# A change to a kernel

A Trainium2 kernel in Tile for eight cores. Each change is traced through the code before it is run; then its result is given, and at the end why.

## The inputs

From the reference program:

~~~python
D_MODEL = 2048
BATCH = 1
SEQ = 1024
DEPTH = 1
D_MIX = D_MODEL
D_HGRN = D_MIX // 2
D_GLA = D_MIX - D_HGRN
HGRN_DK = 128
HGRN_HEADS = D_HGRN // HGRN_DK
HGRN_DV = D_HGRN // HGRN_HEADS
GLA_HEADS = 4
GLA_DK_TOTAL = D_GLA // 2
GLA_DK = GLA_DK_TOTAL // GLA_HEADS
GLA_DV = D_GLA // GLA_HEADS
GLA_GATE_RANK = 16
GLA_GATE_TAU = 16.0
PLE_DIM = 256
CHUNK = 64
EPS = 1e-6
IN_SPLITS = [D_HGRN, D_HGRN, D_HGRN, D_HGRN,
             GLA_DK_TOTAL, GLA_DK_TOTAL, D_GLA, D_GLA,
             GLA_GATE_RANK]
D_IN = sum(IN_SPLITS)
kernel_name = "hgrn2_gla_parallel_heads_ple"
_drawn_inputs = setup_float32
def setup_float32(seed: int = 0) -> dict:
    key = jax.random.key(0)
    ks = jax.random.split(key, 16)
    f32 = jnp.float32
    nrm = lambda k, shape, s: (jax.random.normal(k, shape, f32) * s)
    gain = lambda k, shape: 1.0 + 0.02 * jax.random.normal(k, shape, f32)
    return {
        "x": jax.random.normal(ks[0], (BATCH, SEQ, D_MODEL), f32),
        "p": jax.random.normal(ks[1], (DEPTH, BATCH, SEQ, PLE_DIM), f32),
        "norm_mix_w": gain(ks[2], (DEPTH, D_MODEL)),
        "w_in": nrm(ks[3], (DEPTH, D_MODEL, D_IN), D_MODEL ** -0.5),
        "hgrn_lb": nrm(ks[4], (DEPTH + 1, D_HGRN), 0.1),
        "gla_gate_w2": nrm(ks[5], (DEPTH, GLA_GATE_RANK, GLA_DK_TOTAL), GLA_GATE_RANK ** -0.5),
        "gla_gate_b": nrm(ks[6], (DEPTH, GLA_DK_TOTAL), 0.01),
        "hgrn_norm_w": gain(ks[7], (DEPTH, D_HGRN)),
        "gla_norm_w": gain(ks[8], (DEPTH, D_GLA)),
        "w_out": nrm(ks[9], (DEPTH, D_MIX, D_MODEL), D_MIX ** -0.5),
        "ple_proj": nrm(ks[10], (DEPTH, PLE_DIM, D_MODEL), PLE_DIM ** -0.5),
        "ple_norm_w": gain(ks[11], (DEPTH, D_MODEL)),
        "ple_gate_norm_w": gain(ks[12], (DEPTH, D_MODEL)),
        "ple_gate_w": nrm(ks[13], (DEPTH, D_MODEL, D_MODEL), D_MODEL ** -0.5),
        "ple_gate_b": nrm(ks[14], (DEPTH, D_MODEL), 0.01),
        "final_norm_w": gain(ks[15], (D_MODEL,)),
    }
def setup_float32(seed=0):
    import zlib
    import numpy as np
    out = dict(_drawn_inputs(seed))
    spreads = {}
    factors = {'norm_mix_w': 3.28,
     'hgrn_lb': 8.0,
     'gla_gate_b': 30.002,
     'hgrn_norm_w': 86.989,
     'gla_norm_w': 91.462,
     'ple_norm_w': 200.0,
     'ple_gate_norm_w': 64.0,
     'ple_gate_b': 200.0,
     'final_norm_w': 20.712}
    for name, (base, spread) in spreads.items():
        noise = np.random.default_rng([zlib.crc32(name.encode()), seed]).standard_normal(out[name].shape)
        drawn = base * np.exp(spread * noise) if base else spread * noise
        out[name] = __import__('jax').numpy.asarray(drawn.astype(out[name].dtype))
    for name, factor in factors.items():
        out[name] = (out[name] * factor).astype(out[name].dtype)
    return out
def setup_inputs():
    return {k: jnp.asarray(v).astype(jnp.bfloat16) for k, v in setup_float32(0).items()}
~~~

## The kernel

This version passes the check below.

~~~python
from contextlib import ExitStack
import numpy as np
from concourse import bass, mybir
from concourse.libnrt import PhysicalAddress, get_dma_mask_from_physical, logical_to_physical_core_id
from concourse.kernels.custom_comms.operand import DstId, remote_transfer
BF = mybir.dt.bfloat16
F32 = mybir.dt.float32
U16 = mybir.dt.uint16
ACT = mybir.ActivationFunctionType
OP = mybir.AluOpType
AX = mybir.AxisListType
POOL = mybir.EngineType.Pool
SP = mybir.EngineType.SP
DVE = mybir.EngineType.DVE
PEE = mybir.EngineType.PE
ACTE = mybir.EngineType.Activation
RG = [list(range(8))]
D = 2048
KT = 16
EPS = 1e-6
SCALE = 128.0 ** -0.5
LEVELS = (2, 4, 8, 16, 32, 64)
T = 512
def input_shard_spec():
    return {"x": (None, "core_a", None), "p": (None, None, "core_a", None)}
def core_of(arm, r):
    pd = logical_to_physical_core_id(arm.logical - arm.logical % 8 + r, arm.node_id_4, trn_type="TRN2")
    return PhysicalAddress.from_phys(pd), get_dma_mask_from_physical(int(arm) % 128, pd)
def level_masks():
    j = np.arange(128)[:, None]
    i = np.arange(128)[None, :]
    ms = [((j // 2 == i // 2) & (j <= i))]
    for m in (2, 4, 8):
        ms.append(((j // (2 * m) == i // (2 * m)) & (j % (2 * m) < m))[:, (i[0] % (2 * m)) >= m])
    return np.concatenate([m.astype(np.float32) for m in ms], 1)
def halves(t, m):
    v = t.rearrange("p (n two m) -> p n two m", two=2, m=m)
    return v[:, :, 0, :], v[:, :, 1, :]
def kernel(tc, ins, outs):
    nc = tc.nc
    V, S, G, PE = nc.vector, nc.scalar, nc.gpsimd, nc.tensor
    x, out, w_in = ins["x"][0], outs[0][0], ins["w_in"][0]
    with (
        tc.sbuf_pool(name="big", bufs=1) as big,
        tc.sbuf_pool(name="one", bufs=1) as one,
        tc.sbuf_pool(name="two", bufs=2) as two,
        tc.psum_pool(name="pacc", bufs=3) as pacc,
        tc.psum_pool(name="ptp", bufs=2) as ptp,
        tc.psum_pool(name="psc", bufs=3) as psc,
        ExitStack() as order,
    ):
        def acc(shape=(128, 512), dt=F32):
            return pacc.tile(list(shape), dt, name="acc", tag="acc")
        def tps(shape, dt=BF):
            return ptp.tile(list(shape), dt, name="tp", tag="tp")
        def scb(shape=(128, 4, 128), dt=F32):
            return psc.tile(list(shape), dt, name="sc", tag="sc")
        WH, WG, GAT = 0, 32768, 32768 + 25152
        wf, wq, wi, wz = [big.tile([128, KT, 256], BF, name=f"wh{i}", offset=WH + 8192 * i) for i in range(4)]
        gv = big.tile([128, KT, 272], BF, name="gv", offset=WG)
        gkw = big.tile([128, KT, 128], BF, name="gkw", offset=WG + 8704)
        gqw = big.tile([128, KT, 128], BF, name="gqw", offset=WG + 12800)
        gz = big.tile([128, KT, 256], BF, name="gz", offset=WG + 16896)
        xt = [big.tile([128, D], BF, name=f"xt{i}", offset=GAT + 4096 * i) for i in range(4)]
        xs = [big.tile([128, D], BF, name=f"xs{i}", offset=GAT + 16384 + 4096 * i) for i in range(2)]
        idf = big.tile([128, 128], F32, name="idf", offset=GAT + 24576)
        mkf = big.tile([128, 320], F32, name="mkf", offset=GAT + 25088)
        po = big.tile([128, 4, 256], BF, name="po", offset=GAT + 26368)
        rsB = big.tile([128, T], F32, name="rsB", offset=GAT + 28416)
        UT = GAT + 33024
        uT = big.tile([128, KT, T], BF, name="uT", offset=UT)
        def wload(dst, col, n):
            nc.sync.dma_start(out=dst, in_=w_in[:, bass.ds(col, n)].rearrange("(k p) c -> p k c", p=128))
        def xload(i):
            nc.sync.dma_start(out=xt[i][:], in_=x[i * 128:(i + 1) * 128, :])
        ident_d = nc.inline_tensor(np.eye(128, dtype=np.float32), name="ident_f32")
        masks_d = nc.inline_tensor(level_masks(), name="masks_f32")
        nc.scalar.dma_start(out=idf[:], in_=ident_d[:, :])
        xload(0)
        hg = nc.partition_id() % 4
        warm = one.tile([1, 8], F32, name="warm")
        V.memset(warm[:], 0.0)
        ones = one.tile([128, 128], BF, name="ones")
        V.memset(ones[:], 1.0)
        rows = one.tile([16, 2, 128], BF, name="rows")
        w2 = one.tile([16, 128], BF, name="w2")
        def row(i, n, ap):
            nc.sync.dma_start(out=rows[i:i + n, 1, :], in_=ap.rearrange("(a p) -> a p", p=128))
        nc.scalar.dma_start(out=rows[:, 0, :], in_=ins["norm_mix_w"][0].rearrange("(a p) -> a p", p=128))
        S.activation(out=warm[:], in_=warm[:], func=ACT.Silu)
        wload(gv[:, :, 0:256], hg * 256 + 5120, 256)
        nc.sync.dma_start(out=gv[:, :, 256:272], in_=w_in[:, 7168:7184].rearrange("(k p) c -> p k c", p=128))
        xload(1)
        xload(2)
        xload(3)
        wload(wf[:], hg * 256 + 1024, 256)
        for a in range(2):
            row(4 + 2 * a, 2, ins["hgrn_lb"][a, bass.ds(hg * 256, 256)])
        row(8, 2, ins["hgrn_norm_w"][0, bass.ds(hg * 256, 256)])
        row(10, 2, ins["gla_norm_w"][0, bass.ds(hg * 256, 256)])
        row(12, 1, ins["gla_gate_b"][0, bass.ds(hg * 128, 128)])
        row(0, 4, ins["ple_gate_norm_w"][0, bass.ds(hg * 512, 512)])
        nc.sync.dma_start(out=w2[:], in_=ins["gla_gate_w2"][0, :, bass.ds(hg * 128, 128)])
        wload(wq[:], hg * 256, 256)
        wload(gkw[:], hg * 128 + 4608, 128)
        wload(gqw[:], hg * 128 + 4096, 128)
        nc.sync.dma_start(out=mkf[:], in_=masks_d[:, :])
        wload(wi[:], hg * 256 + 2048, 256)
        wload(wz[:], hg * 256 + 3072, 256)
        wload(gz[:], hg * 256 + 6144, 256)
        nc.sync.dma_start(out=po[:], in_=ins["p"][0, 0, :, :].rearrange("(b p) c -> p b c", p=128))
        plw = one.tile([128, 2, 512], BF, name="plw")
        nc.sync.dma_start(out=plw[:], in_=ins["ple_proj"][0, :, bass.ds(hg * 512, 512)].rearrange("(k p) c -> p k c", p=128))
        pnw = one.tile([128, 512], BF, name="pnw")
        nc.sync.dma_start(out=pnw[:], in_=ins["ple_norm_w"][0:1, bass.ds(hg * 512, 512)].to_broadcast((128, 512)))
        mhalf = one.tile([128, 4], F32, name="mhalf")
        G.memset(mhalf[:], -0.5)
        def rsqrt_into(dst, src):
            G.tensor_tensor(out=dst, in0=src, in1=mhalf[:, 0:src.shape[1]], op=OP.pow)
        ident = one.tile([128, 128], BF, name="ident")
        V.tensor_copy(out=ident[:], in_=idf[:])
        prf = one.tile([128, 32], F32, name="prf")
        def params(i, n):
            prp = tps((128, 16))
            PE.transpose(prp[:, 0:n], rows[0:n, i, :], ident[0:n, 0:n])
            V.tensor_copy(out=prf[:, 16 * i:16 * i + n], in_=prp[:, 0:n])
        params(0, 16)
        nmw, pgw, gb1 = prf[:, 0:16], prf[:, 16:20], prf[:, 28:29]
        vH = one.tile([128, 4, 256], BF, name="vH")
        vG = one.tile([128, 4, 256], BF, name="vG")
        sz = one.tile([128, 4, 512], BF, name="sz")
        st = one.tile([128, 4, 4], F32, name="st")
        def token_proj(i, w, c, n):
            ps = acc((128, n))
            for k in range(KT):
                PE.matmul(ps[:], lhsT=uT[:, k, i * 128:(i + 1) * 128], rhs=w[:, k, c:c + n], start=(k == 0), stop=(k == KT - 1))
            return ps
        def u_stat(i):
            s_ = st[:, i, :]
            S.activation(out=xs[i % 2][:], in_=xt[i][:], func=ACT.Square, scale=D ** -0.5, accum_out=s_[:, 0:1])
            G.tensor_scalar(out=s_[:, 2:3], in0=s_[:, 0:1], scalar1=EPS, scalar2=None, op0=OP.add)
            rsqrt_into(s_[:, 3:4], s_[:, 2:3])
        def u_make(i):
            for q2 in range(2):
                tp = scb((128, 8, 128), BF)
                for a in range(8):
                    k = q2 * 8 + a
                    PE.transpose(tp[:, a, :], xt[i][:, k * 128:(k + 1) * 128], ident[:])
                V.tensor_tensor(out=uT[:, q2 * 8:q2 * 8 + 8, i * 128:(i + 1) * 128], in0=tp[:], in1=nmw[:, q2 * 8:q2 * 8 + 8, None].to_broadcast((128, 8, 128)), op=OP.mult)
        with tc.manual_schedule(engines={DVE, POOL}):
            for i in range(4):
                u_stat(i)
                u_make(i)
            rs_p = tps((128, 4, 128), F32)
            for i in range(4):
                hi = two.tile([128, 128], BF, name="hi", tag="hi")
                lo = two.tile([128, 128], BF, name="lo", tag="lo")
                V.tensor_scalar(out=hi[:], in0=ident[:], scalar1=st[:, i, 3:4], scalar2=None, op0=OP.mult)
                V.scalar_tensor_tensor(out=lo[:], in0=ident[:], scalar=st[:, i, 3:4], in1=hi[:], op0=OP.mult, op1=OP.subtract)
                PE.matmul(rs_p[:, i, :], lhsT=ones[:], rhs=hi[:], start=True, stop=False)
                PE.matmul(rs_p[:, i, :], lhsT=ones[:], rhs=lo[:], start=False, stop=True)
        S.copy(out=rsB[:], in_=rs_p[:].rearrange("p a b -> p (a b)"))
        glr = one.tile([128, 4, 16], BF, name="glr")
        for i in range(4):
            ps = token_proj(i, gv, 0, 272)
            S.activation(out=vG[:, i, :], in_=ps[:, 0:256], func=ACT.Copy, scale=st[:, i, 3:4])
            S.activation(out=glr[:, i, :], in_=ps[:, 256:272], func=ACT.Copy, scale=st[:, i, 3:4])
        params(1, 13)
        dl = one.tile([128, 2], F32, name="dl")
        V.tensor_sub(out=dl[:], in0=prf[:, 20:22], in1=prf[:, 22:24])
        lb = one.tile([128, 2], F32, name="lb")
        S.activation(out=lb[:], in_=dl[:], func=ACT.Tanh, scale=0.5)
        V.tensor_scalar(out=lb[:], in0=lb[:], scalar1=0.5, scalar2=0.5, op0=OP.mult, op1=OP.add)
        c0 = one.tile([128, 2], F32, name="c0")
        V.tensor_scalar(out=c0[:], in0=lb[:], scalar1=0.5, scalar2=0.5, op0=OP.mult, op1=OP.add)
        c1 = one.tile([128, 2], F32, name="c1")
        V.tensor_scalar(out=c1[:], in0=lb[:], scalar1=-0.5, scalar2=0.5, op0=OP.mult, op1=OP.add)
        c1n = one.tile([128, 2], F32, name="c1n")
        V.tensor_scalar(out=c1n[:], in0=lb[:], scalar1=0.5, scalar2=-0.5, op0=OP.mult, op1=OP.add)
        nws = one.tile([128, 4], F32, name="nws")
        V.tensor_scalar(out=nws[:, 0:2], in0=prf[:, 26:28], scalar1=SCALE, scalar2=None, op0=OP.mult)
        V.tensor_scalar(out=nws[:, 2:4], in0=prf[:, 24:26], scalar1=SCALE, scalar2=None, op0=OP.mult)
        mk = one.tile([128, 128], U16, name="mk")
        G.tensor_copy(out=mk[:], in_=mkf[:, 0:128])
        mkl = one.tile([128, 3, 4, 64], U16, name="mkl")
        for a in range(3):
            G.tensor_copy(out=mkl[:, a, :, :], in_=mkf[:, None, 128 + 64 * a:192 + 64 * a].to_broadcast((128, 4, 64)))
        Kz = [[one.tile([128, T], BF, name=f"kz{i}{j}") for j in range(2)] for i in range(2)]
        for a in Kz:
            for b in a:
                G.memset(b[:], 0.0)
        Ab = [one.tile([128, 4, 128], BF, name=f"Ab{i}") for i in range(3)]
        for a in Ab:
            G.memset(a[:], 0.0)
        Qi = [one.tile([128, T], BF, name=f"Qi{i}") for i in range(3)]
        Sl = big.tile([128, 4, 512], F32, name="Sl", offset=WG)
        Sb = one.tile([128, 3, 512], BF, name="Sb")
        Sf = [one.tile([128, 256], BF, name=f"Sf{i}") for i in range(2)]
        Sin = [one.tile([128, 256], BF, name=f"Sin{i}") for i in range(2)]
        for s_ in Sin:
            G.memset(s_[:], 0.0)
        Pc = one.tile([128, 3, 4], F32, name="Pc")
        OFF = (256, 384, 0)
        DV = (128, 128, 256)
        def t16(name, bufs=2):
            return two.tile([128, T], BF, name=name, tag=name, bufs=bufs)
        def t32(name, bufs=2):
            return two.tile([128, T], F32, name=name, tag=name, bufs=bufs)
        def feat_proj(w, c):
            ps = acc()
            for k in range(KT):
                PE.matmul(ps[:], lhsT=w[:, k, c:c + 128], rhs=uT[:, k, :], start=(k == 0), stop=(k == KT - 1))
            return ps
        def ladder(hd, q, k, F, E, kz):
            kev, kod = Kz[kz]
            R = t32("R", 3)
            r = {}
            f0, f1 = halves(F[:], 1)
            r0, r1 = halves(R[:], 1)
            q0, q1 = halves(q[:], 1)
            k0, k1 = halves(k[:], 1)
            Q1 = t16("Q1")
            a0, a1 = halves(Q1[:], 1)
            if hd == 1:
                V.memset(r1, 1.0)
                S.copy(out=halves(kev[:], 1)[0], in_=k0)
                S.copy(out=halves(kod[:], 1)[1], in_=k1)
            else:
                G.memset(r1, 1.0)
                G.tensor_copy(out=halves(kev[:], 1)[0], in_=k0)
                G.tensor_copy(out=halves(kod[:], 1)[1], in_=k1)
            S.copy(out=a0, in_=q0)
            S.copy(out=r0, in_=f1)
            E.tensor_tensor(op=OP.mult, out=a1, in0=q1, in1=f1)
            E.tensor_tensor(op=OP.mult, out=f1, in0=f1, in1=f0)
            for m in LEVELS:
                X = t16(f"X{m}")
                x0, x1 = halves(X[:], m)
                f0, f1 = halves(F[:], m)
                r0, r1 = halves(R[:], m)
                q0, q1 = halves(q[:], m)
                k0, k1 = halves(k[:], m)
                n = T // (2 * m)
                E.tensor_tensor(op=OP.mult, out=x0, in0=k0, in1=r0)
                E.tensor_tensor(op=OP.mult, out=x1, in0=q1, in1=f1)
                E.tensor_tensor(op=OP.mult, out=r0, in0=r0, in1=f1[:, :, m - 1:m].to_broadcast((128, n, m)))
                E.tensor_tensor(op=OP.mult, out=f1, in0=f1, in1=f0[:, :, m - 1:m].to_broadcast((128, n, m)))
                r[m] = X
            Ks = t16("Ks")
            E.tensor_tensor(op=OP.mult, out=Ks[:], in0=k[:], in1=R[:])
            E.tensor_tensor(op=OP.mult, out=Qi[hd][:], in0=q[:], in1=F[:])
            E.tensor_copy(out=Pc[:, hd, 0:3], in_=F[:].rearrange("p (c t) -> p c t", t=128)[:, 0:3, 127])
            r.update(kev=kev, kod=kod, Q1=Q1, q=q, Ks=Ks, F=F)
            return r
        def state_gen(hd, r):
            dv = DV[hd]
            v = (vH[:, :, 0:128], vH[:, :, 128:256], vG[:])[hd]
            o = OFF[hd]
            kp = tps((128, 4, 128))
            for c in range(4):
                PE.transpose(kp[:, c, :], r["Ks"][:, c * 128:(c + 1) * 128], ident[:])
            kT = two.tile([128, 4, 128], BF, name="kT", tag="kT")
            S.copy(out=kT[:], in_=kp[:])
            yield
            yield
            for c2 in range(0, 4, 512 // dv):
                sp = scb((128, 512 // dv, dv))
                for c in range(c2, c2 + 512 // dv):
                    PE.matmul(sp[:, c - c2, :], lhsT=kT[:, c, :], rhs=v[:, c, :], start=True, stop=True)
                for c in range(c2, c2 + 512 // dv):
                    if c == 0:
                        V.tensor_copy(out=Sl[:, 0, o:o + dv], in_=sp[:, 0, :])
                    else:
                        V.scalar_tensor_tensor(out=Sl[:, c, o:o + dv], in0=Sl[:, c - 1, o:o + dv], scalar=r["F"][:, c * 128 + 127:c * 128 + 128], in1=sp[:, c - c2, :], op0=OP.mult, op1=OP.add)
                yield
            S.copy(out=Sf[0][:, o - 256:o - 256 + dv] if hd < 2 else Sf[1][:], in_=Sl[:, 3, o:o + dv])
            for c in (1, 2):
                (G if hd == 2 else V).tensor_tensor(op=OP.mult, out=Pc[:, hd, c:c + 1], in0=Pc[:, hd, c:c + 1], in1=Pc[:, hd, c - 1:c])
        def carry(hd):
            o, dv = OFF[hd], DV[hd]
            si = Sin[1][:] if hd == 2 else Sin[0][:, o - 256:o - 256 + dv]
            for c in range(3):
                V.scalar_tensor_tensor(out=Sb[:, c, o:o + dv], in0=si, scalar=Pc[:, hd, c:c + 1], in1=Sl[:, c, o:o + dv], op0=OP.mult, op1=OP.add)
        def score_gen(hd, r):
            A = Ab[hd]
            ch = [slice(c * 128, (c + 1) * 128) for c in range(4)]
            ps = scb()
            for c in range(4):
                PE.matmul(ps[:, c, :], lhsT=r["kev"][:, ch[c]], rhs=r["Q1"][:, ch[c]], start=True, stop=False)
                PE.matmul(ps[:, c, :], lhsT=r["kod"][:, ch[c]], rhs=r["q"][:, ch[c]], start=False, stop=True)
            V.copy_predicated(out=A[:], mask=mk[:, None, :].to_broadcast((128, 4, 128)), data=ps[:])
            yield
            for i, m in enumerate(LEVELS):
                ps = scb((128, 4, 64))
                for c in range(4):
                    PE.matmul(ps[:, c, :].rearrange("p (n m) -> p n m", m=m), lhsT=r[m][:, ch[c]], rhs=halves(r[m][:, ch[c]], m)[1], start=True, stop=True)
                if m < 16:
                    V.copy_predicated(out=A[:].rearrange("p c (n two m) -> p (c n) two m", two=2, m=m)[:, :, 1, :],
                                      mask=mkl[:, i, :, :].rearrange("p c (n m) -> p (c n) m", m=m), data=ps[:].rearrange("p c (n m) -> p (c n) m", m=m))
                else:
                    for n in range(64 // m):
                        b = 2 * m * n
                        S.copy(out=A[b:b + m, :, b + m:b + 2 * m], in_=ps[b:b + m, :, m * n:m * n + m])
                yield
        def feat_gen(w, c, done):
            ps = acc()
            for k in range(KT):
                PE.matmul(ps[:], lhsT=w[:, k, c:c + 128], rhs=uT[:, k, :], start=(k == 0), stop=(k == KT - 1))
                yield
            done(ps)
        def token_gen(i, w, n, done):
            ps = acc((128, n))
            for k in range(KT):
                PE.matmul(ps[:], lhsT=uT[:, k, i * 128:(i + 1) * 128], rhs=w[:, k, 0:n], start=(k == 0), stop=(k == KT - 1))
                yield
            done(ps)
        def weave(main, side=(), every=4):
            side = iter(side)
            for n, _ in enumerate(main):
                if n % every == every - 1:
                    next(side, None)
            for _ in side:
                pass
        def part(main, side, every):
            for n, _ in enumerate(main):
                if n % every == every - 1:
                    next(side, None)
        order.enter_context(tc.manual_schedule(engines={PEE}))
        glrT = one.tile([16, T], BF, name="glrT")
        gF = t32("F", 3)
        def gate_gen():
            glrT_p = tps((16, T))
            for i in range(4):
                PE.transpose(glrT_p[:, i * 128:(i + 1) * 128], glr[:, i, :], ident[:])
            S.copy(out=glrT[:], in_=glrT_p[:])
            yield
            yield
            lg = acc()
            PE.matmul(lg[:], lhsT=w2[:], rhs=glrT[:], start=True, stop=True)
            ab, mx, mn = [big.tile([128, T], F32, name=f"gt{i}", offset=GAT + 16384 + 2048 * i) for i in range(3)]
            gb1n = one.tile([128, 1], F32, name="gb1n")
            V.tensor_scalar(out=gb1n[:], in0=gb1, scalar1=-1.0, scalar2=None, op0=OP.mult)
            S.activation(out=ab[:], in_=lg[:], func=ACT.Abs, bias=gb1)
            S.activation(out=mx[:], in_=lg[:], func=ACT.Relu, scale=-1.0, bias=gb1n[:])
            S.activation(out=ab[:], in_=ab[:], func=ACT.Exp, scale=-1.0)
            S.activation(out=ab[:], in_=ab[:], func=ACT.Ln, bias=1.0)
            G.tensor_tensor(out=mn[:], in0=mx[:], in1=ab[:], op=OP.add)
            S.activation(out=gF[:], in_=mn[:], func=ACT.Exp, scale=-1.0 / 16.0)
            yield
        pT = one.tile([128, 2, 512], BF, name="pT")
        def pt_gen():
            pT_p = scb((128, 2, 512), BF)
            for a in range(2):
                for b in range(4):
                    PE.transpose(pT_p[:, a, b * 128:(b + 1) * 128], po[:, b, a * 128:(a + 1) * 128], ident[:])
                yield
            S.copy(out=pT[:], in_=pT_p[:])
        Fh = [t32("F", 3) for _ in range(2)]
        kk = [t16("k", 3) for _ in range(3)]
        qq = [t16("q", 3) for _ in range(3)]
        def put_f(hd):
            def done(ps):
                th = fth
                V.tensor_mul(out=th[:], in0=ps[:], in1=rsB[:])
                S.activation(out=th[:], in_=th[:], func=ACT.Tanh, scale=0.5)
                S.activation(out=Fh[hd][:], in_=th[:], func=ACT.Identity, scale=c1[:, hd:hd + 1], bias=c0[:, hd:hd + 1])
                S.activation(out=kk[hd][:], in_=th[:], func=ACT.Identity, scale=c1n[:, hd:hd + 1], bias=c1[:, hd:hd + 1])
            return done
        def put(dst, i, func=ACT.Copy):
            return lambda ps: S.activation(out=dst, in_=ps[:], func=func, scale=st[:, i, 3:4])
        qtmp = big.tile([128, T], F32, name="qtmp", offset=GAT + 22528)
        fth = big.tile([128, T], F32, name="fth", offset=GAT + 30464)
        def put_q(dst):
            def done(ps):
                V.tensor_mul(out=qtmp[:], in0=ps[:], in1=rsB[:])
                S.activation(out=dst, in_=qtmp[:], func=ACT.Silu)
            return done
        def put_k(dst):
            return lambda ps: V.tensor_mul(out=dst, in0=ps[:], in1=rsB[:])
        weave(feat_gen(wf, 0, put_f(0)), gate_gen(), 4)
        weave(feat_gen(wq, 0, put_q(qq[0][:])))
        lad = {0: ladder(0, qq[0], kk[0], Fh[0], V, 0)}
        weave(feat_gen(gkw, 0, put_k(kk[2][:])))
        weave(feat_gen(gqw, 0, put_k(qq[2][:])))
        lad[2] = ladder(2, qq[2], kk[2], gF, G, 1)
        weave(feat_gen(wf, 128, put_f(1)), pt_gen(), 8)
        sg = score_gen(0, lad[0])
        part(feat_gen(wq, 128, put_q(qq[1][:])), sg, 4)
        for i in range(4):
            part(token_gen(i, wi, 256, put(vH[:, i, :], i)), sg, 4)
        lad[1] = ladder(1, qq[1], kk[1], Fh[1], V, 0)
        Yb = [one.tile([128, 4, 512], BF, name=f"Yb{b}") for b in range(4)]
        Hb = [one.tile([128, 4, 516], U16, name=f"Hb{b}") for b in range(4)]
        gat = [big.tile([128, 8, 516], U16, name=f"gat{b}", offset=GAT + 8256 * b) for b in range(4)]
        with tc.collective(replica_groups=RG, shared_outs=[t[:] for t in (*Sin, *Yb, *Hb, *gat)], sems=14) as cc:
            def send_state(i):
                for arm in tc.SwitchCoreId([POOL], n=512):
                    me = arm.logical % 8
                    if me < 4:
                        pa, m = core_of(arm, me + 4)
                        cc.remote_dma(Sin[i][:], Sf[i][:], remote_sem=cc.sems[i], pid=pa.pnc, routing_id=pa.rid, dma_engine_mask=m)
                    else:
                        cc.wait_entry_barrier(synchronizes=[])
                        cc.wait_inc(cc.sems[i], 8, acquire=[Sin[i][:]])
            def share(sem, src, dst):
                for arm in tc.SwitchCoreId([POOL], n=512):
                    me = arm.logical % 8
                    tr = []
                    for d in range(4):
                        pa, m = core_of(arm, me - me % 4 + d)
                        assert m == 0xFFFF
                        tr.append(remote_transfer(dst_ids=[DstId(rid=pa.rid, pnc=pa.pnc)], dma_engine_mask=0xF << (4 * d),
                                                  remote_sem=cc.sems[sem].sem, src=src[:], dst=dst[:, me % 4, :]))
                    cc.remote_dma_fused(tr)
                cc.wait_inc(cc.sems[sem], 16, acquire=[dst[:]])
            wo = big.tile([128, KT, 512], BF, name="wo", offset=WH)
            nc.sync.dma_start(out=wo[:], in_=ins["w_out"][0, :, bass.ds(hg * 512, 512)].rearrange("(k p) c -> p k c", p=128))
            sl_at, wg_at, wz_at, ut_at = [WG], [WG + 8192], [WG + 16896], [UT]
            def late(at, shape, dt, name):
                n = int(np.prod(shape[1:])) * (4 if dt == F32 else 2)
                t = big.tile(list(shape), dt, name=name, offset=at[0])
                at[0] += (n + 31) // 32 * 32
                return t
            rot = {}
            def spin(name, dt=BF, n=512, at=None, bufs=2):
                if name not in rot:
                    rot[name] = [0, [late(at or wg_at, (128, n), dt, f"{name}{i}") for i in range(bufs)]]
                r_ = rot[name]
                r_[0] += 1
                return r_[1][r_[0] % len(r_[1])]
            xq = late(wg_at, (128, 4, 512), BF, "xq")
            nc.sync.dma_start(out=xq[:], in_=x[:, bass.ds(hg * 512, 512)].rearrange("(b p) c -> p b c", p=128))
            def z_gen(i, w, o):
                return token_gen(i, w, 256, put(sz[:, i, o:o + 256], i, ACT.Silu))
            weave(z_gen(0, wz, 256), state_gen(0, lad[0]), 4)
            weave(z_gen(1, wz, 256), state_gen(2, lad[2]), 4)
            send_state(1)
            weave(z_gen(2, wz, 256), state_gen(1, lad[1]), 4)
            send_state(0)
            sg = score_gen(1, lad[1])
            part(z_gen(3, wz, 256), sg, 4)
            gw = big.tile([128, KT, 512], BF, name="gw", offset=WH + 16384)
            nc.sync.dma_start(out=gw[:], in_=ins["ple_gate_w"][0, :, bass.ds(hg * 512, 512)].rearrange("(k p) c -> p k c", p=128))
            part(z_gen(0, gz, 0), sg, 4)
            sg2 = score_gen(2, lad[2])
            zg = z_gen(1, gz, 0)
            for g_ in (sg, sg2):
                for _ in g_:
                    for _ in range(3):
                        next(zg, None)
            for _ in zg:
                pass
            for hd in (2, 0, 1):
                carry(hd)
            def ro_mm(b):
                o = scb((128, 512))
                bs = slice(b * 128, (b + 1) * 128)
                for n, hd in enumerate((2, 0, 1)):
                    os_ = slice(OFF[hd], OFF[hd] + DV[hd])
                    v = (vH[:, b, 0:128], vH[:, b, 128:256], vG[:, b, :])[hd]
                    if b == 0:
                        s_prev = Sin[1][:] if hd == 2 else Sin[0][:, OFF[hd] - 256:OFF[hd] - 256 + DV[hd]]
                    else:
                        s_prev = Sb[:, b - 1, os_]
                    PE.matmul(o[:, os_], lhsT=Ab[hd][:, b, :], rhs=v, start=(n == 0), stop=False, skip_group_check=True)
                    PE.matmul(o[:, os_], lhsT=Qi[hd][:, bs], rhs=s_prev, start=False, stop=True, skip_group_check=True)
                ss = two.tile([128, 4], F32, name="ss", tag="ss")
                sq = spin("sq")
                for hd in range(3):
                    os_ = slice(OFF[hd], OFF[hd] + DV[hd])
                    S.activation(out=sq[:, os_], in_=o[:, os_], func=ACT.Square, scale=SCALE / DV[hd] ** 0.5, accum_out=ss[:, hd:hd + 1])
                G.tensor_scalar(out=ss[:, 0:3], in0=ss[:, 0:3], scalar1=EPS, scalar2=None, op0=OP.add)
                rs = two.tile([128, 4], F32, name="rs", tag="rs", bufs=3)
                rsqrt_into(rs[:, 0:3], ss[:, 0:3])
                return o, rs
            def ro_y(b, o, rs):
                y = spin("y", bufs=4)
                for hd in range(3):
                    os_ = slice(OFF[hd], OFF[hd] + DV[hd])
                    V.scalar_tensor_tensor(out=y[:, os_], in0=o[:, os_], scalar=rs[:, hd:hd + 1], in1=sz[:, b, os_], op0=OP.mult, op1=OP.mult)
                ys[b] = y
            def send_y(b, y):
                tp = tps((128, 4, 128))
                for j in range(4):
                    PE.transpose(tp[:, j, :], y[:, j * 128:(j + 1) * 128], ident[:])
                ym = spin("ym")
                V.tensor_tensor(out=ym[:].rearrange("p (j t) -> p j t", j=4), in0=tp[:], in1=nws[:, :, None].to_broadcast((128, 4, 128)), op=OP.mult)
                yms[b] = ym
            def share_y(b):
                share(2 + b, yms[b], Yb[b])
            ys = {}
            yms = {}
            er = late(sl_at, (128, 4, 512), BF, "er")
            gbb = late(ut_at, (128, 512), BF, "gbb")
            nc.sync.dma_start(out=gbb[:], in_=ins["ple_gate_b"][0:1, bass.ds(hg * 512, 512)].to_broadcast((128, 512)))
            fnw = late(ut_at, (128, 512), BF, "fnw")
            nc.sync.dma_start(out=fnw[:], in_=ins["final_norm_w"][bass.ds(hg * 512, 512)].rearrange("(a d) -> a d", a=1).to_broadcast((128, 512)))
            Hm = [late(ut_at, (128, 516), U16, f"Hm{b}") for b in range(4)]
            def e_mm(b):
                ps = acc()
                for a in range(2):
                    PE.matmul(ps[:], lhsT=pT[:, a, b * 128:(b + 1) * 128], rhs=plw[:, a, :], start=(a == 0), stop=(a == 1))
                sq = spin("sq")
                S.activation(out=sq[:], in_=ps[:], func=ACT.Square, accum_out=Hm[b][:, 514:516].bitcast(F32))
                return ps
            def e_out(b, ps):
                V.scalar_tensor_tensor(out=er[:, b, :], in0=ps[:], scalar=0.5, in1=pnw[:], op0=OP.mult, op1=OP.mult)
            with tc.manual_schedule(engines={PEE, DVE, POOL, ACTE}):
                zg = z_gen(2, gz, 0)
                for _ in range(9):
                    next(zg)
                r0 = ro_mm(0)
                for _ in zg:
                    pass
                r1 = ro_mm(1)
                ro_y(0, *r0)
                zg = z_gen(3, gz, 0)
                for _ in range(13):
                    next(zg)
                send_y(0, ys[0])
                share_y(0)
                for _ in zg:
                    pass
                r2 = ro_mm(2)
                ro_y(1, *r1)
                r3 = ro_mm(3)
                e0 = e_mm(0)
                e1 = e_mm(1)
                send_y(1, ys[1])
                share_y(1)
                ro_y(2, *r2)
                e_out(0, e0)
                e2 = e_mm(2)
                send_y(2, ys[2])
                share_y(2)
                ro_y(3, *r3)
                e_out(1, e1)
                e_out(2, e2)
            hf = [late(ut_at, (128, 512), F32, f"hf{b}") for b in range(4)]
            def w_out(b):
                ps = acc()
                for s in range(4):
                    for j in range(4):
                        k = 8 + 2 * s + j if j < 2 else 2 * s + j - 2
                        PE.matmul(ps[:], lhsT=Yb[b][:, s, j * 128:(j + 1) * 128], rhs=wo[:, k, :], start=(s + j == 0), stop=(s + j == 6))
                        yield
                V.tensor_add(out=hf[b][:], in0=ps[:], in1=xq[:, b, :])
            def share_h(b):
                hb = spin("hb", at=ut_at, bufs=1)
                V.tensor_copy(out=hb[:], in_=hf[b][:])
                sq = spin("sq")
                S.activation(out=sq[:], in_=hf[b][:], func=ACT.Square, accum_out=Hm[b][:, 512:514].bitcast(F32))
                tp = tps((128, 4, 128))
                for j in range(4):
                    PE.transpose(tp[:, j, :], hb[:, j * 128:(j + 1) * 128], ident[:])
                V.tensor_tensor(out=Hm[b][:, 0:512].bitcast(BF).rearrange("p (j t) -> p j t", j=4), in0=tp[:], in1=pgw[:, :, None].to_broadcast((128, 4, 128)), op=OP.mult)
                share(6 + b, Hm[b], Hb[b])
            def gate_mm(b):
                ps = acc()
                for s in range(4):
                    for j in range(4):
                        PE.matmul(ps[:], lhsT=Hb[b][:, s, j * 128:(j + 1) * 128].bitcast(BF), rhs=gw[:, 4 * s + j, :], start=(s + j == 0), stop=(s + j == 6))
                return ps
            def gate_sums(b):
                sm = two.tile([128, 4], F32, name="sm", tag="sm")
                sums = Hb[b][:].rearrange("p s f -> p (s f)").bitcast(F32).rearrange("p (s f) -> p f s", s=4)[:, 256:258, :]
                V.reduce_sum(out=sm[:, 0:2], in_=sums, axis=AX.X)
                V.tensor_scalar(out=sm[:, 0:2], in0=sm[:, 0:2], scalar1=1.0 / D, scalar2=EPS, op0=OP.mult, op1=OP.add)
                rsqrt_into(sm[:, 2:4], sm[:, 0:2])
                return sm
            def gate_e(b, sm):
                e2 = spin("e2", at=wz_at)
                V.tensor_scalar(out=e2[:], in0=er[:, b, :], scalar1=sm[:, 3:4], scalar2=None, op0=OP.mult)
                return e2
            def gate_tanh(b, sm, ps):
                lgt = spin("lgt", F32, at=wz_at)
                V.scalar_tensor_tensor(out=lgt[:], in0=ps[:], scalar=sm[:, 2:3], in1=gbb[:], op0=OP.mult, op1=OP.add)
                S.activation(out=lgt[:], in_=lgt[:], func=ACT.Tanh, scale=0.5)
                return lgt
            def gate_mm2(b, ps, c):
                for s in range(4):
                    for j in range(4):
                        PE.matmul(ps[:], lhsT=Hb[b][:, s, j * 128:(j + 1) * 128].bitcast(BF), rhs=gw[:, 4 * s + j, c:c + 256], start=(s + j == 0), stop=(s + j == 6))
            def gate_last(b, sm, e2, pss):
                cs = [slice(0, 256), slice(256, 512)]
                lgt = [spin("lgt", F32, at=wz_at) for _ in range(2)]
                for c in range(2):
                    V.scalar_tensor_tensor(out=lgt[c][:, 0:256], in0=pss[c][:], scalar=sm[:, 2:3], in1=gbb[:, cs[c]], op0=OP.mult, op1=OP.add)
                    S.activation(out=lgt[c][:, 0:256], in_=lgt[c][:, 0:256], func=ACT.Tanh, scale=0.5)
                finish(1, ("D", 0, 4), ("SP", 0, 4), ("A", 4, 6))
                for c in range(2):
                    V.scalar_tensor_tensor(out=lgt[c][:, 0:256], in0=lgt[c][:, 0:256], scalar=1.0, in1=e2[:, cs[c]], op0=OP.add, op1=OP.mult)
                for c in range(2):
                    V.tensor_add(out=hf[b][:, cs[c]], in0=hf[b][:, cs[c]], in1=lgt[c][:, 0:256])
                total(2)
                send_g(b)
            def gate_out(b, e2, lgt):
                V.scalar_tensor_tensor(out=lgt[:], in0=lgt[:], scalar=1.0, in1=e2[:], op0=OP.add, op1=OP.mult)
                V.tensor_add(out=hf[b][:], in0=hf[b][:], in1=lgt[:])
                if b > 0:
                    total(b - 1)
                send_g(b)
            def send_g(b):
                sq = spin("sq")
                om = spin("om", U16, 516, at=wz_at)
                S.activation(out=sq[:], in_=hf[b][:], func=ACT.Square, scale=D ** -0.5, accum_out=om[:, 512:514].bitcast(F32))
                V.tensor_mul(out=om[:, 0:512].bitcast(BF), in0=hf[b][:], in1=fnw[:])
                for arm in tc.SwitchCoreId([POOL], n=512):
                    me = arm.logical % 8
                    pa, m = core_of(arm, 0)
                    cc.remote_dma(gat[b][:, me, 0:514], om[:, 0:514], remote_sem=cc.sems[10 + b], pid=pa.pnc, routing_id=pa.rid, dma_engine_mask=m)
            fss = {}
            def total(b):
                fss[b] = fs = two.tile([128, 8], F32, name="fs", tag="fs")
                for arm in tc.SwitchCoreId([POOL, DVE] if b == 3 else [POOL], n=512):
                    if arm.logical % 8 == 0:
                        cc.wait_inc(cc.sems[10 + b], 4 * 16 + 4 * 8, acquire=[gat[b][:]])
                        v = gat[b][:].rearrange("p r f -> p (r f)").bitcast(F32).rearrange("p (q s f) -> p q s f", q=2, s=4)[:, :, :, 256]
                        if b < 3:
                            f4 = fs[:, 0:4].rearrange("p (q s) -> p q s", q=2)
                            G.tensor_tensor(out=f4, in0=v[:, :, 0:2], in1=v[:, :, 2:4], op=OP.add)
                            G.tensor_tensor(out=fs[:, 4:6], in0=f4[:, :, 0], in1=f4[:, :, 1], op=OP.add)
                            G.tensor_scalar(out=fs[:, 4:6], in0=fs[:, 4:6], scalar1=EPS, scalar2=None, op0=OP.add)
                        else:
                            V.reduce_sum(out=fs[:, 4:6], in_=v, axis=AX.X)
                            V.tensor_scalar(out=fs[:, 4:6], in0=fs[:, 4:6], scalar1=EPS, scalar2=None, op0=OP.add)
                        rsqrt_into(fs[:, 6:8], fs[:, 4:6])
            def finish(b, *work):
                engs = sorted({{"D": DVE, "A": ACTE, "SP": SP, "AQ": ACTE}[w[0]] for w in work}, key=str)
                for arm in tc.SwitchCoreId(engs, n=512):
                    if arm.logical % 8 == 0:
                        for e, lo, hi in work:
                            q = lo // 4
                            g4 = gat[b][:, lo:hi, 0:512].bitcast(BF)
                            f = fss[b][:, 6 + q:7 + q]
                            if e == "A":
                                S.activation(out=g4, in_=g4, func=ACT.Copy, scale=f)
                            elif e == "D":
                                V.tensor_scalar(out=g4, in0=g4, scalar1=f, scalar2=None, op0=OP.mult)
                            else:
                                (nc.sync if e == "SP" else nc.scalar).dma_start(out=out[512 * q + 128 * b:512 * q + 128 * b + 128, :].rearrange("p (r f) -> p r f", f=512), in_=g4)
            w = w_out(0)
            for _ in range(6):
                next(w)
            send_y(3, ys[3])
            share_y(3)
            weave(w)
            weave(w_out(1))
            e_out(3, e_mm(3))
            share_h(0)
            weave(w_out(2))
            share_h(1)
            weave(w_out(3))
            share_h(2)
            ps = gate_mm(0)
            share_h(3)
            with tc.manual_schedule(engines={PEE, DVE, POOL, ACTE}):
                sm = gate_sums(0)
                e2 = gate_e(0, sm)
                for b in range(3):
                    if b < 2:
                        ps1 = gate_mm(b + 1)
                    else:
                        ps1 = [acc((128, 256)) for _ in range(2)]
                        for c in range(2):
                            gate_mm2(3, ps1[c], 256 * c)
                    lgt = gate_tanh(b, sm, ps)
                    ps, sm = ps1, gate_sums(b + 1)
                    if b == 2:
                        finish(0, ("A", 0, 2), ("D", 2, 4), ("SP", 0, 4), ("A", 4, 6))
                    gate_out(b, e2, lgt)
                    e2 = gate_e(b + 1, sm)
                    if b == 2:
                        finish(0, ("D", 6, 8), ("SP", 4, 8))
                gate_last(3, sm, e2, ps)
                finish(1, ("D", 6, 8), ("SP", 4, 8))
                finish(2, ("D", 0, 4), ("SP", 0, 4), ("D", 4, 6), ("A", 6, 8), ("SP", 4, 8))
                total(3)
                finish(3, ("D", 0, 4), ("SP", 0, 4), ("A", 4, 6), ("D", 6, 8), ("AQ", 4, 8))
~~~

## The check

Each version is built for the chip and then run in the instruction-level simulator with its race detector on. The run must end, and the outputs must be finite and agree with the reference within bounds. A version can fail by a data race, a semaphore race, a deadlock, NaN or inf, wrong values, a read of memory that it has not written, or a refusal by the build. The simulator fills memory that was never written with NaN and refuses most reads of bytes that still belong to an earlier tile. Tile gives a tile its slot at its first write; tiles of one tag take their slots in the order in which the code first writes them, while other ready work may be reordered; a deadlock over slots is found when the kernel is built. The race detector takes semaphore waits and drains, with what follows from them, as order. Queue order serves between TensorE's matmuls and transposes, except in the row-tile case below; on another engine it does not order a compute instruction's write after an earlier compute instruction's read, whatever the distance. It also counts as data races, when nothing orders them, two engines on one PSUM bank and 32-partition quadrant, reads included; two matmuls from different row tiles of one tiling mode into one bank and quadrant; and two Pool instructions in which different Q7 cores both read or both write the same 16 partitions, the cores being counted from each operand's start partition. A wait on an engine's compute instruction covers its earlier compute instructions. Most reads of SBUF or PSUM bytes last written under another tensor's name are refused, padding included.

## Change 1, to the kernel above

~~~diff
--- before.py
+++ after.py
@@ -1,4 +1,5 @@
 from contextlib import ExitStack
+from itertools import chain
 import numpy as np
 from concourse import bass, mybir
 from concourse.libnrt import PhysicalAddress, get_dma_mask_from_physical, logical_to_physical_core_id
@@ -88,9 +89,10 @@
             nc.sync.dma_start(out=rows[i:i + n, 1, :], in_=ap.rearrange("(a p) -> a p", p=128))
         nc.scalar.dma_start(out=rows[:, 0, :], in_=ins["norm_mix_w"][0].rearrange("(a p) -> a p", p=128))
         S.activation(out=warm[:], in_=warm[:], func=ACT.Silu)
-        wload(gv[:, :, 0:256], hg * 256 + 5120, 256)
+        xload(1)
+        for a in range(2):
+            nc.sync.dma_start(out=gv[:, 8 * a:8 * a + 8, 0:256], in_=w_in[1024 * a:1024 * a + 1024, bass.ds(hg * 256 + 5120, 256)].rearrange("(k p) c -> p k c", p=128))
         nc.sync.dma_start(out=gv[:, :, 256:272], in_=w_in[:, 7168:7184].rearrange("(k p) c -> p k c", p=128))
-        xload(1)
         xload(2)
         xload(3)
         wload(wf[:], hg * 256 + 1024, 256)
@@ -438,18 +440,17 @@
             weave(z_gen(2, wz, 256), state_gen(1, lad[1]), 4)
             send_state(0)
             sg = score_gen(1, lad[1])
-            part(z_gen(3, wz, 256), sg, 4)
+            part(z_gen(3, wz, 256), sg, 3)
             gw = big.tile([128, KT, 512], BF, name="gw", offset=WH + 16384)
             nc.sync.dma_start(out=gw[:], in_=ins["ple_gate_w"][0, :, bass.ds(hg * 512, 512)].rearrange("(k p) c -> p k c", p=128))
-            part(z_gen(0, gz, 0), sg, 4)
-            sg2 = score_gen(2, lad[2])
-            zg = z_gen(1, gz, 0)
-            for g_ in (sg, sg2):
-                for _ in g_:
-                    for _ in range(3):
-                        next(zg, None)
-            for _ in zg:
-                pass
+            zg = chain(*(z_gen(i, gz, 0) for i in range(4)))
+            def fill(n):
+                for _ in range(n):
+                    next(zg, None)
+            for _ in sg:
+                fill(3)
+            for _ in score_gen(2, lad[2]):
+                fill(2)
             for hd in (2, 0, 1):
                 carry(hd)
             def ro_mm(b):
@@ -474,7 +475,7 @@
                 rsqrt_into(rs[:, 0:3], ss[:, 0:3])
                 return o, rs
             def ro_y(b, o, rs):
-                y = spin("y", bufs=4)
+                y = spin("y", bufs=4, at=sl_at)
                 for hd in range(3):
                     os_ = slice(OFF[hd], OFF[hd] + DV[hd])
                     V.scalar_tensor_tensor(out=y[:, os_], in0=o[:, os_], scalar=rs[:, hd:hd + 1], in1=sz[:, b, os_], op0=OP.mult, op1=OP.mult)
@@ -496,31 +497,26 @@
             fnw = late(ut_at, (128, 512), BF, "fnw")
             nc.sync.dma_start(out=fnw[:], in_=ins["final_norm_w"][bass.ds(hg * 512, 512)].rearrange("(a d) -> a d", a=1).to_broadcast((128, 512)))
             Hm = [late(ut_at, (128, 516), U16, f"Hm{b}") for b in range(4)]
+            es = one.tile([128, 4], F32, name="es")
             def e_mm(b):
                 ps = acc()
                 for a in range(2):
                     PE.matmul(ps[:], lhsT=pT[:, a, b * 128:(b + 1) * 128], rhs=plw[:, a, :], start=(a == 0), stop=(a == 1))
                 sq = spin("sq")
-                S.activation(out=sq[:], in_=ps[:], func=ACT.Square, accum_out=Hm[b][:, 514:516].bitcast(F32))
+                S.activation(out=sq[:], in_=ps[:], func=ACT.Square, accum_out=es[:, b:b + 1])
                 return ps
             def e_out(b, ps):
                 V.scalar_tensor_tensor(out=er[:, b, :], in0=ps[:], scalar=0.5, in1=pnw[:], op0=OP.mult, op1=OP.mult)
             with tc.manual_schedule(engines={PEE, DVE, POOL, ACTE}):
-                zg = z_gen(2, gz, 0)
-                for _ in range(9):
-                    next(zg)
+                fill(9)
                 r0 = ro_mm(0)
-                for _ in zg:
-                    pass
+                fill(8)
                 r1 = ro_mm(1)
                 ro_y(0, *r0)
-                zg = z_gen(3, gz, 0)
-                for _ in range(13):
-                    next(zg)
+                fill(12)
                 send_y(0, ys[0])
                 share_y(0)
-                for _ in zg:
-                    pass
+                fill(3)
                 r2 = ro_mm(2)
                 ro_y(1, *r1)
                 r3 = ro_mm(3)
@@ -531,6 +527,7 @@
                 ro_y(2, *r2)
                 e_out(0, e0)
                 e2 = e_mm(2)
+                fill(64)
                 send_y(2, ys[2])
                 share_y(2)
                 ro_y(3, *r3)
@@ -546,6 +543,7 @@
                         yield
                 V.tensor_add(out=hf[b][:], in0=ps[:], in1=xq[:, b, :])
             def share_h(b):
+                V.tensor_copy(out=Hm[b][:, 514:516].bitcast(F32), in_=es[:, b:b + 1])
                 hb = spin("hb", at=ut_at, bufs=1)
                 V.tensor_copy(out=hb[:], in_=hf[b][:])
                 sq = spin("sq")
~~~

### Trace

1. The hunks, in order.
 - An import of `chain`.
 - `xload(1)` moves ahead, and the 256-column load of `gv` becomes two DMAs over k 0..7 and 8..15.
 - Score phase: `part(z_gen(3, wz, 256), sg, 3)`. One chained generator `zg` over the four `gz` projections replaces separate ones, advanced by `fill`. Touches pool tag "acc" (3 banks), `sz`, `uT`, `gz`.
 - `y` moves from `wg_at` to `sl_at`, the region of `Sl`.
 - New `es` (128 by 4, F32, pool "one") takes the accumulator output of `e_mm` in place of `Hm[b][:, 514:516]`.
 - The manual block gets `fill(9)`, `fill(8)`, `fill(12)`, `fill(3)`, `fill(64)`.
 - `share_h` copies `es[:, b:b + 1]` into `Hm[b][:, 514:516]`.

2. The `gv` load. For a=0 it writes `gv[:, 0:8, 0:256]` from rows 0..1023; for a=1, `gv[:, 8:16, 0:256]` from rows 1024..2047. With p=128 each source view is 128 by 8 by 256, matching the destination, and k = 8a + local k agrees with the old layout. Columns 256:272 come from their own DMA. All 16 by 272 columns are written before `token_proj`. The moved `xload(1)` fills a separate tile. Closed.

3. Trip counts. `score_gen` yields 1 + 6 = 7 times. `part` with every=3 over 16 trips advances `sg` at n = 2, 5, 8, 11, 14, five times. Two yields remain, so `for _ in sg: fill(3)` makes 6 steps. `score_gen(2, ...)` has 7 yields at 2 steps, 14. Total 20 on entry to the block. Then 29, 37, 49, 52, and `fill(64)` finishes.
 Each `token_gen` yields 16 times, and its `done(ps)` runs on the following `next`. So `sz[:, 0, 0:256]` is written at step 17, `sz[:, 1]` at 33, `sz[:, 2]` at 49, `sz[:, 3]` at the 65th call.

4. Does any `ro_y` read `sz` before its write in code order? `ro_y(0)` comes after step 37, with 17 done. `ro_y(1)` comes after 52, with 33 done. `ro_y(2)` comes after 52, with 49 reached exactly by `fill(12)`: 37 + 12 = 49, whose call runs `done` for block 2 and then the first matmul of block 3. `ro_y(3)` follows `fill(64)`; from 52 there are 12 yields left and the 13th call runs the last `done`, well inside 64. The `wz` halves were all completed by their own loops. No read comes early.

5. PSUM tag "acc". Block 3 of z opens its bank at step 49 and holds it after 4 matmuls. `e_mm(0)` and `e_mm(1)` take the other two. `e_mm(2)` is a fourth tile while z3 is unfinished until `fill(64)`, which PE reaches only after `e_mm(2)`. Is that a cycle? `e_out(0, e0)` stands before `e_mm(2)`, and e0's other reader is the `Square` in `e_mm(0)`; both can finish without z3.
 On DVE, `e_out(0)` is behind `send_y(1)` and `ro_y(2)`. These need PE work written before `e_mm(2)`, `sz[:, 2]`, and the Pool ops of `ro_mm(2)`, which follow `share_y(0)`; that share needs y0 on each core, all earlier. On ACT the put of z3 comes after the `Square` of `e_mm(2)`, so it blocks nothing. A strict rotation of slots would hand e2 the bank of z3 and lock, but slots come from a free pool, and e0's bank is then the free one. Closed on that ground; this is the narrowest place.

6. The mid-accumulation bank of z3. PE writes other banks between its matmuls. The Trainium skill's page on PSUM says `first_mm` clears bits only in the bank containing the output, and two live tiles do not share a bank. The sum of z3 survives. The count after `start=(k == 0)` is intact too, since `fill` resumes the same generator.

7. `uT` now lives until `fill(64)`. Which writes under `UT` come before that? `gbb` and `fnw` are DMAs on the SP queue; they wait for the release of `uT`, and nothing that z3 needs stands behind them on SP (the `gw`, `wo` and `xq` loads were issued earlier). The old write of `Hm` in `e_mm(0)` would have waited for `uT` on ACT ahead of z3's put. It now goes to `es`, which is in pool "one" and overlaps nothing. `hf`, `hb` and `Hm` are first written in `w_out` and `share_h`, after the block. No cycle.

8. `gz` also lives longer. The `wg_at` region is WG+8192: `xq` 4096 bytes to 12288, `sq` 2048 to 14336, `ym` 2048 to 16384. `gz` begins at 16896. The old `y` would have pushed `y`/`ym` over `gz`; now none reaches it. `wz_at` tiles (`e2`, `lgt`, `om`) are first created in the gate phase, after `fill(64)`.

9. `y` in `sl_at`. `er` is created first, at WG..WG+4096, since `ro_y` runs later; `y` takes 4 times 1024 bytes, WG+4096..WG+8192. `Sl` is 8192 bytes, so `y` ends exactly at `xq`. The y bytes are rows 2 and 3 of `Sl`. Last readers are `carry` (DVE, c 0..2), the scan in `state_gen`, and the ACT copies into `Sf`, all written before the block. The first write of y waits for the release of `Sl`; `carry` waits for `Sin`, and that arrives by `send_state`, independent of y. Each of the four y tiles is used once. Closed.

10. `es` and `Hm`. ACT writes `es[:, b]` in `e_mm(b)`, `e_mm(3)` included, before `share_h(0)`. DVE copies one F32 to `Hm[b][:, 514:516]`; with 0:512 and 512:514 also written in `share_h`, the whole 516 columns are written before `share(6 + b, ...)`. `gate_sums` reads F32 columns 256 and 257, which are those two. The destination is SBUF and 4-byte aligned at byte 1028.

11. Space. `big` ends at 90944 + 16384 = 107328. Pool "one" was 66336 and becomes 66368 with `es` padded to 32 bytes. Pool "two" sums to 38176 (R 6144, F 6144, k and q 3072 each, X 12288, Q1, Ks, kT 2048 each, hi and lo 1024, small tiles 288). The total is 211872 against about 212992 by the Trainium skill's SBUF page. It fits by about 1 KiB.

12. Other places. `gw` overlays `wi` and `wz`, whose last readers, `z_gen(3, wz, 256)` included, precede its DMA. Semaphores and the order of sends and waits on Pool are unchanged. "sc" tiles r0..r3 keep their old order against `ro_y`. The name `zg` is bound only once, so `fill` keeps the chain.

13. Weighing. No fault was met. The riskiest new access is the `acc` bank of `e_mm(2)` while z3 is open, closed by `e_out(0, e0)` standing before it. Next is y over `Sl`, closed by `carry` preceding it. A deadlock over the acc slots is the residual risk. The forecast is a pass.

Verdict before the run: it passes the check (chance of passing: 86 in 100).

### Result

The version passed the check.

## Why change 1 passed

A near version deadlocked:

~~~text
concourse.bass_interp.DeadlockException: Deadlock detected!
Tile gbb_2666 (needed by I-2667, InstDMACopy from kernel.py::496) is waiting for a slot of tag 'offset=90944 bytes=1024 bufs=1 align_bytes=32' of pool 'big' (bufs=1); live tiles on the bytes of that tag's free slots: uT_130.
Tile ym1_2752 (needed by I-2753, InstTensorTensor from kernel.py::488) is waiting for a slot of tag 'offset=52224 bytes=1024 bufs=1 align_bytes=32' of pool 'big' (bufs=1); live tiles on the bytes of that tag's free slots: gz_119.
[cut]
~~~

From that version to this one:

~~~diff
--- before.py
+++ after.py
@@ -476,5 +476,5 @@
                 return o, rs
             def ro_y(b, o, rs):
-                y = spin("y", bufs=4)
+                y = spin("y", bufs=4, at=sl_at)
                 for hd in range(3):
                     os_ = slice(OFF[hd], OFF[hd] + DV[hd])
@@ -498,4 +498,5 @@
             nc.sync.dma_start(out=fnw[:], in_=ins["final_norm_w"][bass.ds(hg * 512, 512)].rearrange("(a d) -> a d", a=1).to_broadcast((128, 512)))
             Hm = [late(ut_at, (128, 516), U16, f"Hm{b}") for b in range(4)]
+            es = one.tile([128, 4], F32, name="es")
             def e_mm(b):
                 ps = acc()
@@ -503,5 +504,5 @@
                     PE.matmul(ps[:], lhsT=pT[:, a, b * 128:(b + 1) * 128], rhs=plw[:, a, :], start=(a == 0), stop=(a == 1))
                 sq = spin("sq")
-                S.activation(out=sq[:], in_=ps[:], func=ACT.Square, accum_out=Hm[b][:, 514:516].bitcast(F32))
+                S.activation(out=sq[:], in_=ps[:], func=ACT.Square, accum_out=es[:, b:b + 1])
                 return ps
             def e_out(b, ps):
@@ -543,4 +544,5 @@
                 V.tensor_add(out=hf[b][:], in0=ps[:], in1=xq[:, b, :])
             def share_h(b):
+                V.tensor_copy(out=Hm[b][:, 514:516].bitcast(F32), in_=es[:, b:b + 1])
                 hb = spin("hb", at=ut_at, bufs=1)
                 V.tensor_copy(out=hb[:], in_=hf[b][:])
~~~

The deciding rule, stated by the message, is that a tile takes its bytes only once no live tile holds them. Here `fill(64)` comes after `send_y(1, ys[1])` and `e_mm(2)`, so `gz` and `uT` stay live until then.

With `y` in `wg_at`, xq, sq and y take 4096, 2048 and 4096 bytes from WG+8192. That puts `ym0` at WG+18432 and `ym1`, which `spin` returns first, at WG+19456 = 52224, inside `gz` (WG+16896 to WG+25088), as printed. DVE then stops in `send_y(0, ys[0])`. Behind it `ro_y(1, *r1)` cannot make the y that PE's transposes in `send_y(1, ys[1])` need, and the last `gz` matmuls follow those on PE: a cycle. `at=sl_at` moves y to WG+4096..WG+8192, and ym ends at WG+16384.

A second cycle is likely, its lines cut: `Hm[b]` lies in `ut_at`, so the Square of `e_mm(0)` would wait for `uT`, while `e_mm(2)` needs a freed acc bank before `fill(64)`. `es` removes it. The `gbb` wait on `uT` is a consequence.

The kernel before the change ended `z_gen(3, gz, 0)` on PE right after the transposes of `send_y(0, ys[0])`, before any `e_mm`. The deadlock came at build, so nothing reached a chip.

The trace in hindsight. The forecast was right. Step 8 decided it, with steps 7 and 9: ym now ends at WG+16384, 512 bytes below `gz`; y fits exactly between `er` and `xq`; and the accumulator no longer waits for `uT`. The recount agrees: 20 steps on entry, then 29, 37, 49, 52, and 211872 bytes against about 208 KiB. Step 5 called the acc bank the narrowest place and step 13 the riskiest, yet the printed deadlock lines concern `gz` and `uT`. Step 5 relied on slots coming from a free pool, which the build accepted. The result also bears out the space count of step 11.

To carry over. When a change makes matmuls run later, list every tile placed by offset over their operands. Check that no engine must write such a tile before work that those matmuls follow.
